# A change to a kernel

A Trainium2 kernel in Tile. Each change is traced through the code before it is run; then its result is given, and at the end why.

## The inputs

From the reference program:

~~~python
D_MODEL = 1024
BATCH = 1
SEQ = 256
DEPTH = 4
N_MIXERS = 3
HD = 64
H_MIX = 12
H_MEM = 4
MIX_W = H_MIX * HD
MEM_W = H_MEM * HD
N_MEM = 256
D_FF = 2816
ROPE_THETA = 10000.0
EPS = 1e-6
NEG = -1e30
FORCE = 1e9
RET_H = 6
RET_DK = 64
RET_DV = 128
RET_CHUNK = 128
DSA_H = 12
IDX_H = 8
IDX_D = 64
DSA_TOPK_MAX = 256
Q_BLK = 128
NSA_H = 12
NSA_G = 4
CMP_L = 32
CMP_S = 16
SLC_L = 64
SLC_N_MAX = 16
WIN = 512
SLC_Q_BLK = 16
N_A = (DEPTH + 2) // 3
N_B = (DEPTH + 1) // 3
N_C = DEPTH // 3
RET_SIZES = [RET_H * RET_DK, RET_H * RET_DK, RET_H * RET_DV, RET_H * RET_DV, MEM_W]
DSA_SIZES = [DSA_H * HD, HD, HD, IDX_H * IDX_D, IDX_D, IDX_H, MEM_W]
NSA_SIZES = [NSA_H * HD] + [NSA_G * HD] * 6 + [NSA_H * 3, MEM_W]
RET_COLS = sum(RET_SIZES)
DSA_COLS = sum(DSA_SIZES)
NSA_COLS = sum(NSA_SIZES)
kernel_name = 'hybrid_interleaved_retention_dsa_nsa_macaron'
_drawn_inputs = setup_inputs
def setup_inputs(seed: int = 0) -> dict:
    key = jax.random.key(seed)
    ks = jax.random.split(key, 24)
    f32 = jnp.float32
    def nrm(k, shape, fan_in):
        return jax.random.normal(k, shape, f32) * (fan_in ** -0.5)
    def gain(k, shape):
        return 1.0 + 0.05 * jax.random.normal(k, shape, f32)
    return {
        'x': jax.random.normal(ks[0], (BATCH, SEQ, D_MODEL), f32),
        'mem': jax.random.normal(ks[1], (BATCH, N_MEM, D_MODEL), f32),
        'ffn_norm': gain(ks[2], (DEPTH, 2, D_MODEL)),
        'ffn_w_gate': nrm(ks[3], (DEPTH, 2, D_MODEL, D_FF), D_MODEL),
        'ffn_w_up': nrm(ks[4], (DEPTH, 2, D_MODEL, D_FF), D_MODEL),
        'ffn_w_down': nrm(ks[5], (DEPTH, 2, D_FF, D_MODEL), D_FF),
        'mix_norm': gain(ks[6], (DEPTH, D_MODEL)),
        'w_out': nrm(ks[7], (DEPTH, MIX_W + MEM_W, D_MODEL), MIX_W + MEM_W),
        'mem_norm': gain(ks[8], (DEPTH, D_MODEL)),
        'mem_w_kv': nrm(ks[9], (DEPTH, D_MODEL, 2 * MEM_W), D_MODEL),
        'mem_qn': gain(ks[10], (DEPTH, HD)),
        'mem_kn': gain(ks[11], (DEPTH, HD)),
        'ret_w_in': nrm(ks[12], (N_A, D_MODEL, RET_COLS), D_MODEL),
        'dsa_w_in': nrm(ks[13], (N_B, D_MODEL, DSA_COLS), D_MODEL),
        'dsa_qn': gain(ks[14], (N_B, HD)),
        'dsa_kn': gain(ks[15], (N_B, HD)),
        'nsa_w_in': nrm(ks[16], (N_C, D_MODEL, NSA_COLS), D_MODEL),
        'nsa_qn': gain(ks[17], (N_C, HD)),
        'nsa_kn': gain(ks[18], (N_C, 3, HD)),
        'nsa_cmp_pos_k': 0.1 * jax.random.normal(ks[19], (N_C, CMP_L, HD), f32),
        'nsa_cmp_pos_v': 0.1 * jax.random.normal(ks[20], (N_C, CMP_L, HD), f32),
        'nsa_cmp_wk': nrm(ks[21], (N_C, CMP_L, HD, HD), CMP_L * HD),
        'nsa_cmp_wv': nrm(ks[22], (N_C, CMP_L, HD, HD), CMP_L * HD),
    }
def setup_inputs(seed=0):
    import zlib
    import numpy as np
    out = dict(_drawn_inputs(seed))
    spreads = {}
    factors = {'mem_norm': 4.438,
     'mem_qn': 5.937,
     'mem_kn': 6.04,
     'dsa_qn': 5.957,
     'dsa_kn': 6.41,
     'nsa_qn': 6.382,
     'nsa_kn': 6.835,
     'nsa_cmp_pos_k': 5.347}
    for name, (base, spread) in spreads.items():
        noise = np.random.default_rng([zlib.crc32(name.encode()), seed]).standard_normal(out[name].shape)
        drawn = base * np.exp(spread * noise) if base else spread * noise
        out[name] = __import__('jax').numpy.asarray(drawn.astype(out[name].dtype))
    for name, factor in factors.items():
        out[name] = (out[name] * factor).astype(out[name].dtype)
    return out
~~~

## The kernel

This version passes the check below. Parts that the changes do not touch are left out, as marked.

~~~python
from contextlib import ExitStack
import numpy as np
import concourse.bass as bass
import concourse.tile as tile
from concourse import mybir
F32 = mybir.dt.float32
F32R = mybir.dt.float32r
BF = mybir.dt.bfloat16
AF = mybir.ActivationFunctionType
OP = mybir.AluOpType
AX = mybir.AxisListType
PSUM = bass.MemoryType.PSUM
DEPTH = 4
NEG = -1.0e30
GONE = -3.0e38
EPS = 1e-6
FFN_ORDER = [("g", 0), ("g", 1), ("g", 2), ("g", 3), ("d", 0), ("g", 4), ("g", 5), ("d", 1),
             ("g", 6), ("g", 7), ("d", 2), ("g", 8), ("g", 9), ("d", 3), ("g", 10), ("d", 5), ("d", 4)]
C_CS, C_TRI, C_GI, C_DK, C_CM, C_ANY, C_CCS, C_BM = 0, 256, 384, 390, 396, 524, 525, 653
C_N = 657
B_ID, B_NEG, B_TRI, B_CMP = 0, 128, 256, 512
B_N = 542
def constants():
    f = np.zeros((128, C_N), np.float32)
    inv = np.float32(10000.0) ** (-np.arange(32, dtype=np.float32) / np.float32(32))
    def cs(pos):
        ang = (pos.astype(np.float32)[:, None] * inv[None, :]).astype(np.float64)
        c, s = np.cos(ang), np.sin(ang)
        return np.concatenate([c, c, -s, s], axis=1)
# ... lines 30 to 33 left out
    f[:60, C_BM:C_BM + 4] = np.tile(np.arange(4), 15)[:, None] == np.arange(4)
# ... lines 35 to 42 left out
    b[:, B_NEG:B_NEG + 128] = np.eye(128) * NEG
    b[:, B_TRI + 128:B_TRI + 256] = p[None, :] > p[:, None]
    for t in range(2):
        b[:, B_CMP + 15 * t:B_CMP + 15 * t + 15] = (31 + 16 * np.arange(15))[None, :] > (p + 128 * t)[:, None]
    return f, b.astype(mybir.dt.np(BF))
HALVES = 9
WAIT = {"rq": 2, "rk": 3, "mq": 1, "dq": 1, "ik": 3, "dk": 4, "iq": 1, "nk": 3, "h": 2, "mkv": 4, "m0": 2, "m1": 1,
        "z": 1, "ck": 3, "cv": 4, "cw": 1, "g": 1}
WARM = 9
A1, A2, A4 = 12, 13, 9
BANKS = {"A": ("A", 4), "B": ("B", 2), "C": ("C", 2)}
CHUNK_DECAY = [float(np.exp(128 * np.log(1.0 - 2.0 ** (-5.0 - h)))) for h in range(6)]
class Net:
    def __init__(self, ctx, tc, a, layers):
        self.tc, self.nc, self.a = tc, tc.nc, a
        self.layers = layers
        def pool(name, **k):
            return ctx.enter_context(tc.tile_pool(name=name, bufs=1, **k))
        self.cp, self.wp, self.ap, self.sp = pool("const"), pool("weights"), pool("act"), pool("small")
        self.ps = pool("psum", space=PSUM)
        self.units, self.raw, self.parts = [], {}, {}
        self.n_fetch = self.n_split = 0
        self.seq, self.due, self.queue, self.rate, self.memkv = [], [], [[], []], 1, {}
        self.st, self.splits = [{}, {}], []
        self.plan()
    def t4(self, shape, name, dt=F32):
        return self.ap.tile(shape, dt, name=name, tag="a4", bufs=A4)
    def t2(self, shape, name, dt=F32):
        return self.ap.tile(shape, dt, name=name, tag="a2", bufs=A2)
    def t1(self, shape, name, dt=F32):
        return self.ap.tile(shape, dt, name=name, tag="a1", bufs=A1)
    def ts(self, n, name):
        if n <= 16:
            return self.sp.tile([128, n], F32, name=name, tag="s16", bufs=40)
        return self.sp.tile([128, n], F32, name=name, tag="s60", bufs=5)
    def bank(self, name, kind):
        tag, bufs = BANKS[kind]
        return self.ps.tile([128, 512], F32, name=name, tag=tag, bufs=bufs)
    def pA(self, name):
        return [self.bank(f"{name}{b}", "A") for b in range(2)]
    def pB(self, name):
        return self.bank(name, "B")
    def pC(self, name):
        return self.bank(name, "C").rearrange("p (a b) -> p a b", a=4)
    def plan(self):
        a = self.a
        def ffn(i, j):
            for kind, u in FFN_ORDER:
                if kind == "g":
                    self.units.append(("w", [a["gu"][i, j, u, 0], a["gu"][i, j, u, 1]], None))
                elif u < 5:
                    self.units.append(("w", [a["dn"][i, j, 2 * u], a["dn"][i, j, 2 * u + 1]], None))
                else:
                    self.units.append(("w", [a["dn"][i, j, 10]], None))
        def memory(i):
            self.units.append(("w", [a["memT"]], None))
            self.units.append(("w", [a["mkv"][i, 0], a["mkv"][i, 1]], i))
            self.seq.append((len(self.units) - 2, 2))
        def both(n):
            self.seq += [(n, 0), (n, 1)]
        for j, i in enumerate(self.layers):
            n = len(self.units)
            ffn(i, 0)
            for u in range(n, len(self.units)):
                both(u)
            if j == 0:
                memory(i)
            kind = i % 3
            names = {0: ["ret"] * 5, 1: ["dsa0", "dsa1", "dsa2", "dsa2"],
                     2: ["nsa0", "nsa1", "nsa2", "nsa0", "nsa0", "nsa3"]}[kind]
            seen = {}
            for n in names:
                u = seen[n] = seen.get(n, -1) + 1
                w = a[n]
                idx = (i // 3, u) if n == "ret" else (u,)
                self.units.append(("w", [w[idx + (0,)], w[idx + (1,)]], None))
                both(len(self.units) - 1)
            if j + 1 < len(self.layers):
                memory(self.layers[j + 1])
            for u in range(2):
                self.units.append(("w", [a["wout"][i, u, 0], a["wout"][i, u, 1]], None))
            n = len(self.units)
            self.seq += [(n - 2, 0), (n - 1, 0), (n - 2, 1), (n - 1, 1)]
            ffn(i, 1)
            for u in range(n, len(self.units)):
                both(u)
    def fetch(self):
# ... lines 130 to 134 left out
        for ap in self.units[u][1]:
            n = ap.shape[1]
            r = self.wp.tile([128, n], F32, name="raw", tag="raw", bufs=3)
# ... lines 138 to 143 left out
    def split(self):
# ... lines 145 to 148 left out
        self.parts[u] = []
        gain = self.units[u][2]
        def quarter(b, r, q):
            n = r.shape[1]
            hi = self.wp.tile([128, n // 2], F32R, name="hi", tag="hi", bufs=HALVES)
            lo = self.wp.tile([128, n // 2], F32R, name="lo", tag="lo", bufs=HALVES)
# ... lines 155 to 169 left out
    def split_some(self, n, upto=-1):
        while self.splits and (n > 0 or self.splits[0][0] <= upto):
            self.splits.pop(0)[1]()
            n -= 1
    def advance(self):
        self.fetch()
        self.split()
    def mm3(self, out, ah, al, bh, bl, start, stop):
        mm = self.nc.tensor.matmul
        mm(out, ah, bh, start=start, stop=False)
        mm(out, ah, bl, start=False, stop=False)
        mm(out, al, bh, start=False, stop=stop)
    def project(self, out, s, u, order=range(8)):
        pr = self.parts[u]
        n = pr[0][0].shape[1] // 2
        order = list(order)
        for i, k in enumerate(order):
            wh, wl = pr[k // 2]
            c = slice(k % 2 * n, k % 2 * n + n)
            self.mm3(out[:, :n], s[0][:, k], s[1][:, k], wh[:, c], wl[:, c], i == 0, i == len(order) - 1)
            if i == 3:
                self.tick()
        return n
    def tick(self):
        due, self.due = self.due, []
        for n, fn in due:
            if n <= 1:
                fn()
            else:
                self.due.append((n - 1, fn))
        self.split_some(1 if len(self.splits) < 9 else 2)
        for q in self.queue:
            for _ in range(self.rate):
                if q:
                    q.pop(0)()
    def later(self, n, fn):
        self.due.append((n, fn))
    def flush(self, t):
        due, self.due = self.due, []
        for _, fn in due:
            fn()
        while self.queue[t]:
            self.queue[t].pop(0)()
    def rsqrt(self, ss, n, mul, add, name, rows=128):
        nc = self.nc
        m = self.ts(n, name + "_m")
        nc.gpsimd.tensor_scalar(m[:rows], ss, mul, add, op0=OP.mult, op1=OP.add)
        r = self.ts(n, name)
        nc.gpsimd.tensor_tensor(r[:rows], m[:rows], self.neghalf[:rows, :n], op=OP.pow)
        return r
    def norm_half(self, t, g, b, st):
        nc = self.nc
        if b == 0:
            st["s"] = (self.ap.tile([128, 8, 128], F32R, name=f"sh{t}", bufs=1),
                       self.ap.tile([128, 8, 128], F32R, name=f"sl{t}", bufs=1))
# ... lines 225 to 235 left out
    def norm_stats(self, t, st):
        nc = self.nc
        scr = self.t4([128, 1024], "scr")
        ss = self.ts(1, "ss")
        nc.scalar.activation(scr, self.X[t], AF.Square, accum_out=ss)
        r = self.rsqrt(ss, 1, 1.0 / 1024, EPS, "rstd")
        rh = self.ts(1, "rh")
        nc.gpsimd.tensor_scalar(rh, r, 0.5, None, op0=OP.mult)
        r2 = self.ts(1, "r2")
        nc.gpsimd.tensor_tensor(r2, r, r, op=OP.mult)
        st["n"] = (st["s"], r, rh, r2)
    def rope(self, dst, src, cs, heads, name, dup=0):
        nc = self.nc
        c, s = cs
        n = heads * 64
        a = (self.t2 if n > 256 else self.t1)([128, heads, 64], name + "_a")
        b = (self.t2 if n > 256 else self.t1)([128, heads, 64], name + "_b")
        shp = [128, heads, 64]
        v = src.rearrange("p (h d) -> p h d", d=64)
        bc = lambda x, w: x[:, None, :].to_broadcast([128, heads, w])
        nc.vector.tensor_mul(a, v, bc(c, 64))
        nc.vector.tensor_mul(b[:, :, :32], v[:, :, 32:], bc(s[:, :32], 32))
        nc.vector.tensor_mul(b[:, :, 32:], v[:, :, :32], bc(s[:, 32:], 32))
        return a, b
    def head_sq(self, src, heads, scale, name):
        nc = self.nc
        n = heads * 64
        sq = (self.t2 if n > 256 else self.t1)([128, heads, 64], name + "_sq")
        nc.scalar.activation(sq.rearrange("p h d -> p (h d)"), src, AF.Square, scale=scale)
        ss = self.ts(heads, name + "_ss")
        nc.vector.tensor_reduce(ss, sq, axis=AX.X, op=OP.add)
        return ss
    def turn(self, dst, srcs, eng, rows=128):
        nc = self.nc
        p = self.pC("pT")
        for k, s in enumerate(srcs):
            nc.tensor.transpose(p[:, k, :rows], s, self.ident[:rows, :rows])
        if eng == "act":
            nc.scalar.activation(dst, p[:, :len(srcs), :rows], AF.Copy)
        else:
            nc.vector.tensor_copy(dst, p[:, :len(srcs), :rows])
    def group(self, nk, heads, mask, scale, values, out, name):
        nc = self.nc
        nh = len(heads)
        m = nh // 2
        nch = nk // 128
        k = {}
        def weights():
            S = k["S"] = self.pA(name + "_s")
            Sv = [x[:, :m * nk].rearrange("p (m k) -> p m k", k=nk) for x in S]
            for b in range(2):
                if mask is not None:
                    n = mask.shape[1]
                    nc.tensor.matmul(Sv[b][:, :, nk - n:], self.cb[:, B_NEG:B_NEG + 128],
                                     mask[:, None, :].to_broadcast([128, m, n]), start=True, stop=True)
                for h in range(b, nh, 2):
                    nc.tensor.matmul(Sv[b][:, h // 2], heads[h][0](), heads[h][1], start=mask is None, stop=True,
                                     skip_group_check=mask is not None)
            mx = self.ts(nh, "mx")
            nb = self.ts(nh, "nb")
            swap = lambda x: x.rearrange("p (m b) -> p b m", b=2)
            P = k["P"] = self.t4([128, nh, nk], name + "_p")
            for b in range(2):
                nc.vector.tensor_reduce(swap(mx)[:, b], Sv[b], axis=AX.X, op=OP.max)
                nc.vector.scalar_tensor_tensor(swap(nb)[:, b], swap(mx)[:, b], -1.0, swap(scale)[:, b],
                                               op0=OP.mult, op1=OP.mult)
                for h in range(b, nh, 2):
                    nc.scalar.activation(P[:, h], Sv[b][:, h // 2], AF.Exp, bias=nb[:, h:h + 1],
                                         scale=scale[:, h:h + 1])
        def products():
            P = k["P"]
            items = [(h, c) for b in range(2) for h in range(b, nh, 2) for c in range(nch)]
            O = k["S"][0][:, :nh * 65].rearrange("p (h d) -> p h d", d=65)
            for g in range(0, len(items), 4):
                it = items[g:g + 4]
                PT = self.t2([128, 4, 128], name + "_pt")
                self.turn(PT[:, :len(it)], [P[:, h, c * 128:(c + 1) * 128] for h, c in it],
                          "act" if (g // 4) % 2 else "dve")
                for j, (h, c) in enumerate(it):
                    nc.tensor.matmul(O[:, h], PT[:, j], values(c, h), start=c == 0, stop=c == nch - 1)
            den = self.ts(nh, "den")
            nc.vector.reciprocal(den, O[:, :, 64])
            out(O, den)
        return weights, products
    def push_groups(self, t, groups):
        q = self.queue[t]
        for i, (w, p) in enumerate(groups):
            q.append(w)
            if i:
                q.append(groups[i - 1][1])
        q.append(groups[-1][1])
    def y_turn(self, t, ops, y, ks):
        nc = self.nc
        if not ops:
            ops["s"] = (self.ap.tile([128, 8, 128], F32R, name=f"sh{t}", bufs=1),
                        self.ap.tile([128, 8, 128], F32R, name=f"sl{t}", bufs=1))
        st = ops["s"]
        p = self.pC("pT")
        for i, k in enumerate(ks):
            nc.tensor.transpose(p[:, i], y[:, k * 128:(k + 1) * 128], self.ident)
        i = 0
        while i < len(ks):
            j = i + 1
            while j < len(ks) and ks[j] == ks[j - 1] + 1:
                j += 1
            d = slice(ks[i], ks[i] + j - i)
            nc.scalar.activation(st[0][:, d], p[:, i:j], AF.Copy)
            nc.vector.tensor_sub(st[1][:, d], p[:, i:j], st[0][:, d].bitcast(F32))
            i = j
    def mem_chain(self):
        for i in self.layers:
            um = yield
            self.mem_kv(i, um, um + 1)
    def mem_kv(self, i, um, uw):
        nc = self.nc
        mh, ml = zip(*self.parts[um])
        kT = self.t2([128, 2, 256], "mkT")
        V = self.t2([128, 2, 4, 65], "mV")
# ... lines 354 to 356 left out
            def __init__(self, tiles, c):
                self.t, self.c = [x.rearrange("p (k m) -> p k m", k=4) for x in tiles], c
            def __getitem__(self, key):
                return self.t[key[1] // 4][:, key[1] % 4, self.c]
        for m in range(2):
# ... lines 362 to 375 left out
            nc.gpsimd.tensor_tensor(k1, k0, rk[:, :, None].to_broadcast([128, 4, 64]), op=OP.mult)
            def turn(k1=k1, c=c):
                pt = self.pC("pT")
                for j in range(2):
                    nc.tensor.transpose(pt[:, j], k1[:, 2 * j:2 * j + 2].rearrange("p h d -> p (h d)"), self.ident)
                nc.scalar.activation(kT[:, :, c], pt[:, :2], AF.Copy, scale=self.mqk[:, i:i + 1])
            self.later(WAIT["mkv"], turn)
            self.tick()
    def mem_query(self, t, i, src, r, y):
        nc = self.nc
        q = self.t1([128, 256], "mq")
        nc.scalar.activation(q, src, AF.Copy, scale=r)
        ss = self.head_sq(src, 4, r, "mq")
        sc = self.rsqrt(ss, 4, 1.0, 64 * EPS, "msc")
        qT = self.t1([128, 2, 128], "mqT")
        self.later(WAIT["mq"], lambda: self.turn(qT, [q[:, :128], q[:, 128:]], "dve"))
        kT, V = self.memkv[i]
        e = lambda h: slice(h % 2 * 64, h % 2 * 64 + 64)
        heads = [(lambda h=h: qT[e(h), h // 2], kT[e(h), h // 2]) for h in range(4)]
        def out(O, den):
            nc.vector.tensor_mul(y[:, 768:].rearrange("p (h d) -> p h d", d=64), O[:, :, :64],
                                 den[:, :, None].to_broadcast([128, 4, 64]))
        return self.group(256, heads, None, sc, lambda c, h: V[:, c, h], out, "mem")
    def retention(self, t, ops, i, nrm):
        nc, L = self.nc, self.L
# ... lines 401 to 403 left out
        que = self.queue[t]
# ... lines 405 to 413 left out
        flat = lambda x: x.rearrange("p h d -> p (h d)")
# ... lines 415 to 423 left out
        qT = self.t2([128, 3, 128], "rqT")
# ... lines 425 to 428 left out
        mem = self.mem_query(t, i, p[:, 256:], r, y)
# ... lines 430 to 433 left out
        kT = self.t2([128, 3, 128], "rkT")
        self.later(WAIT["rk"], lambda: self.turn(kT, [flat(kd[:, 2 * j:2 * j + 2]) for j in range(3)], "act"))
        A = self.t4([128, 2, 3, 128], "rA")
        def inner():
            S = self.pA("rs")
            for b in range(2):
                for h in range(b, 6, 2):
                    e = slice(h % 2 * 64, h % 2 * 64 + 64)
                    nc.tensor.matmul(S[b][:, h // 2 * 128:h // 2 * 128 + 128], kT[e, h // 2], qT[e, h // 2],
                                     start=True, stop=True)
                nc.vector.tensor_mul(A[:, b], S[b][:, :384].rearrange("p (m k) -> p m k", k=128),
                                     cst[:, None, C_TRI:C_TRI + 128].to_broadcast([128, 3, 128]))
# ... lines 446 to 461 left out
        def outer():
            O = self.pA("ro")
# ... lines 464 to 467 left out
                    nc.tensor.matmul(Ov(h), qT[e, h // 2], L["state"][e, h // 2], start=True, stop=False)
# ... lines 469 to 500 left out
        nc.scalar.activation(th, p, AF.Tanh, scale=rh)
        nc.vector.scalar_tensor_tensor(sg[:, 256:], th, 1.0, p, op0=OP.add, op1=OP.mult)
        def last():
            nc.vector.tensor_mul(y[:, 256:768], onf[:, 256:], sg[:, 256:])
            self.y_turn(t, ops, y, [2, 3, 4, 5])
        que += [lambda: self.y_turn(t, ops, y, [6, 7, 0, 1]), last]
    def queries(self, t, p, r, cs, sc, z, qT):
        nc = self.nc
        ss = self.head_sq(p[:, :384], 6, r, "dq")
        rq = self.rsqrt(ss, 6, 1.0, 64 * EPS, "dq")
        nc.gpsimd.tensor_scalar(sc[:, 6 * z:6 * z + 6], rq, r, None, op0=OP.mult)
        q = self.t2([128, 6, 64], "dq")
        a, b = self.rope(None, p[:, :384], cs, 6, "dq")
        nc.vector.tensor_add(q, a, b)
        qt = self.t2([128, 3, 128], "dqT")
        qT.append(qt)
        flat = lambda x: x.rearrange("p h d -> p (h d)")
        self.later(WAIT["dq"], lambda: self.turn(qt, [flat(q[:, 2 * j:2 * j + 2]) for j in range(3)], "act"))
    def dsa(self, t, ops, i, nrm):
        nc, L = self.nc, self.L
        s, r, rh, r2 = nrm
        que = self.queue[t]
        nk = 128 * (t + 1)
        y = self.t4([128, 1024], f"y{t}")
        flat = lambda x: x.rearrange("p h d -> p (h d)")
# ... lines 526 to 539 left out
        ss = self.head_sq(p[:, 64:128], 1, r, "dk")
        rk = self.rsqrt(ss, 1, 1.0 / 64, EPS, "drk")
        rr = self.ts(1, "drr")
        nc.gpsimd.tensor_tensor(rr, rk, r, op=OP.mult)
# ... lines 544 to 547 left out
        nc.gpsimd.tensor_scalar(k, ab(k0), rr, None, op0=OP.mult)
# ... lines 549 to 551 left out
        mem = self.mem_query(t, i, p[:, 200:456], r, y)
# ... lines 553 to 569 left out
        def score(h0):
            S = self.pA("is")
# ... lines 572 to 582 left out
        def select():
            for _ in range(8):
                m8 = self.ts(8, "m8")
                nc.vector.max(m8, acc[:, :nk])
                nc.vector.match_replace(acc[:, :nk], in_to_replace=m8, in_values=acc[:, :nk], imm_value=GONE)
            nc.vector.scalar_tensor_tensor(unsel[:, :nk], acc[:, :nk], GONE,
                                           self.cb[:, B_TRI + 256 - nk:B_TRI + 256],
                                           op0=OP.not_equal, op1=OP.max)
        que += [lambda: score(0), lambda: score(4), select]
        mask = unsel[:, :nk]
        sc = self.ts(12, "dsc")
        qT = []
# ... lines 595 to 599 left out
        steps = [[0, 1, 2, 3], [4, 5, 6, 7], [8, 9, 10, 11]] if t else [list(range(6)), list(range(6, 12))]
        groups = []
        e = lambda h: slice(h % 2 * 64, h % 2 * 64 + 64)
        for hs in steps:
            heads = [(lambda h=h: qT[h // 6][e(h), h % 6 // 2], L["kT"][e(h), :nk]) for h in hs]
            def out(O, den, hs=hs):
                nc.vector.tensor_mul(
                    y[:, hs[0] * 64:hs[-1] * 64 + 64].rearrange("p (h d) -> p h d", d=64), O[:, :, :64],
                    den[:, :, None].to_broadcast([128, len(hs), 64]))
                self.y_turn(t, ops, y, list(range(hs[0] // 2, hs[-1] // 2 + 1)))
            groups.append(self.group(nk, heads, mask, sc[:, hs[0]:hs[-1] + 1], lambda c, h: L["v"][:, c], out, "dsa"))
        que.append(lambda: self.y_turn(t, ops, y, [6, 7]))
        self.push_groups(t, groups)
    def nsa(self, t, ops, i, nrm):
        nc, L = self.nc, self.L
        s, r, rh, r2 = nrm
        que = self.queue[t]
        nk = 128 * (t + 1)
        nb = 15 if t else 7
        nr = 4 * nb
        y = self.t4([128, 1024], f"y{t}")
        flat = lambda x: x.rearrange("p h d -> p (h d)")
        cst = self.cf
        sc = self.ts(12, "nsc")
        qT = []
        Q = lambda h: qT[h // 6][h % 2 * 64:h % 2 * 64 + 64, h % 6 // 2]
        u = yield
        if t == 0:
            L["z"] = [self.t4([128, 16, 15, 4], f"z{c}") for c in "kv"]
            L["cw"] = self.wp.tile([128, 2048], F32, name="raw", tag="raw", bufs=3)
            nc.sync.dma_start(L["cw"], self.a["cw"])
            L["ckT"] = self.ts(60, "ckT")
            L["bd"] = self.t1([128, 4, 64], "bd")
        ckT, bd = L["ckT"], L["bd"]
        cw = L["cw"].rearrange("p (c l e) -> p c l e", c=2, l=16)
        p = self.pB("p2")
        self.project(p, s, u)
        kc = self.t4([128, 2, 4, 2, 64], "kc")
        for c in range(2):
            nc.scalar.activation(kc[:, c], p[:, 256 * c:256 * c + 256].rearrange("p (g o d) -> p g o d", g=4, o=1)
                                 .to_broadcast([128, 4, 2, 64]), AF.Copy, scale=r)
        W = {}
        def blocks(c):
            pt = self.pC("pT")
            for g in range(4):
                nc.tensor.transpose(pt[:, g], kc[:, c, g].rearrange("p a d -> p (a d)"), self.ident)
            for l2 in range(2):
                e = slice(64 * l2, 64 * l2 + 64)
                for half in range(2):
                    m0 = 1 if (half and not t) else 0
                    m1 = 7 if (t and not half) else 8
                    n0 = m0 + 8 * t - half
                    n = m1 - m0
                    src = pt[e].rearrange("p g (m l o) -> p l m g o", l=8, o=2)[:, :, m0:m1, :, l2]
                    pos = self.cpos[c][e, 8 * half:8 * half + 8]
                    nc.vector.tensor_tensor(
                        L["z"][c][e, 8 * half:8 * half + 8, n0:n0 + n], src,
                        pos[:, :, None, None].to_broadcast([64, 8, n, 4]), op=OP.add)
        def conv(c, kv):
            pc = self.pC("pT").rearrange("p a b -> p (a b)")
            for lp in range(16):
                nc.tensor.matmul(pc[:60, :64], L["z"][c][:, lp].rearrange("p n g -> p (n g)"), cw[:, c, lp],
                                 start=lp == 0, stop=lp == 15)
            nc.scalar.activation(kv, pc[:60, :64], AF.Copy)
        def compress_k():
            cm = self.t2([128, 512], "cm")[:60]
            kv, sq, ka, kb, kk = cm[:, :64], cm[:, 128:192], cm[:, 192:256], cm[:, 256:320], cm[:, 320:448]
# ... lines 667 to 676 left out
            nc.vector.tensor_scalar(kk.rearrange("p (a d) -> p a d", a=2),
                                    ka[:, None, :].to_broadcast([60, 2, 64]), rc[:60], None, op0=OP.mult)
        def compress_v():
            vv = self.t1([128, 64], "cv")[:60]
            conv(1, vv)
            nc.vector.tensor_mul(bd[:60], vv[:, None, :].to_broadcast([60, 4, 64]),
                                 cst[:60, C_BM:C_BM + 4, None].to_broadcast([60, 4, 64]))
            self.turn(ckT[:, None, :60], [W["kk"]], "dve", rows=60)
        def cmp_weights():
            S = W["S"] = self.pA("cs")
            Sv = [x[:, :6 * nb].rearrange("p (m n) -> p m n", n=nb) for x in S]
            mx = self.ts(12, "cmx")
            mxv = mx.rearrange("p (m b) -> p b m", b=2)
            for b in range(2):
                nc.tensor.matmul(Sv[b], self.cb[:, B_NEG:B_NEG + 128],
                                 self.cb[:, None, B_CMP + 15 * t:B_CMP + 15 * t + nb].to_broadcast([128, 6, nb]),
                                 start=True, stop=True)
                for h in range(b, 12, 2):
                    e = slice(b * 64, b * 64 + 64)
                    nc.tensor.matmul(Sv[b][:, h // 2], Q(h),
                                     ckT[e, :nr].rearrange("p (n g) -> p g n", g=4)[:, h % 4],
                                     start=False, stop=True, skip_group_check=True)
                nc.vector.tensor_reduce(mxv[:, b], Sv[b], axis=AX.X, op=OP.max)
            D = self.t1([128, 3, nb, 4], "cd")
            for b in range(2):
                for g in range(2):
                    nc.vector.tensor_sub(D[:, :, :, 2 * g + b],
                                         Sv[b].rearrange("p (r g) n -> p g r n", g=2)[:, g],
                                         mx.rearrange("p (r g) -> p g r", g=4)[:, 2 * g + b, :, None]
                                         .to_broadcast([128, 3, nb]))
            nc.gpsimd.tensor_tensor(D, D, sc.rearrange("p (r o g) -> p r o g", r=3, o=1)
                                    .to_broadcast([128, 3, nb, 4]), op=OP.mult)
            P = W["P"] = self.t1([128, 3, nb, 4], "cp")
            nc.scalar.activation(P.rearrange("p r n g -> p (r n g)"), D.rearrange("p r n g -> p (r n g)"), AF.Exp)
            den = W["den"] = self.ts(12, "cden")
            nc.vector.tensor_reduce(den.rearrange("p (r g) -> p r g", g=4), P.rearrange("p r n g -> p r g n"),
                                    axis=AX.X, op=OP.add)
            nc.vector.reciprocal(den, den)
            nc.vector.tensor_mul(den, den, gt[:, :12])
        def cmp_products():
            P, S, den = W["P"], W["S"], W["den"]
            PT = self.t2([128, 3, 128], "cpt")
            pp = self.pC("pT")
            for j in range(3):
                nc.tensor.transpose(pp[:nr, j], P[:, j].rearrange("p n g -> p (n g)"), self.ident)
            nc.scalar.activation(PT[:nr], pp[:nr, :3], AF.Copy)
            for j in range(3):
                nc.tensor.matmul(S[j // 2][:, j % 2 * 256:j % 2 * 256 + 256], PT[:nr, j], flat(bd)[:nr],
                                 start=True, stop=True)
            for b, (h0, n) in enumerate(((0, 8), (8, 4))):
                nc.vector.tensor_mul(y[:, h0 * 64:(h0 + n) * 64].rearrange("p (h d) -> p h d", d=64),
                                     S[b][:, :n * 64].rearrange("p (h d) -> p h d", d=64),
                                     den[:, h0:h0 + n, None].to_broadcast([128, n, 64]))
        self.later(WAIT["z"], lambda: blocks(0))
        self.later(WAIT["z"] + 1, lambda: blocks(1))
        if t:
            self.later(WAIT["ck"], compress_k)
            self.later(WAIT["cv"], compress_v)
        for z in range(2):
            u = yield
            p = self.pB("p1")
            self.project(p, s, u)
            if not z:
                gt = self.ts(36, "gt")
                nc.scalar.activation(gt, p[:, 384:420], AF.Tanh, scale=rh)
                nc.gpsimd.tensor_scalar(gt, gt, 0.5, 0.5, op0=OP.mult, op1=OP.add)
                if not t:
                    nc.gpsimd.tensor_scalar(gt[:, :12], gt[:, :12], cst[:, C_ANY:C_ANY + 1], None, op0=OP.mult)
            self.queries(t, p, r, L["qcs"][t], sc, z, qT)
        que += [lambda: None] * WAIT["cw"] + [cmp_weights, lambda: None, cmp_products]
        u = yield
        if t == 0:
            L["kT"] = self.t4([128, 4, 256], "nkT")
            L["v"] = [self.t2([128, 2, 4, 65], f"nv{c}") for c in "sw"]
            for v in L["v"]:
                nc.gpsimd.memset(v[:, :, :, 64:65], 1.0)
        p = self.pB("p3")
        self.project(p, s, u)
        ss = self.head_sq(p, 8, r, "nk")
        rk = self.rsqrt(ss, 8, 1.0 / 64, EPS, "nrk")
        rr = self.ts(8, "nrr")
        nc.gpsimd.tensor_scalar(rr, rk, r, None, op0=OP.mult)
        k = self.t2([128, 8, 64], "nk")
        for b_ in range(2):
            a, b = self.rope(None, p[:, 256 * b_:256 * b_ + 256], L["kcs"][b_][t], 4, "nk")
            nc.vector.tensor_add(k[:, 4 * b_:4 * b_ + 4], a, b)
        kn = self.t2([128, 8, 64], "nkn")
        nc.gpsimd.tensor_tensor(kn, k, rr[:, :, None].to_broadcast([128, 8, 64]), op=OP.mult)
        self.later(WAIT["nk"], lambda: self.turn(L["kT"][:, :, t * 128:t * 128 + 128],
                                        [flat(kn[:, 2 * j:2 * j + 2]) for j in range(4)], "act"))
        u = yield
        p = self.pB("p4")
        self.project(p, s, u)
        for b_ in range(2):
            nc.scalar.activation(L["v"][b_][:, t, :, :64],
                                 p[:, 256 * b_:256 * b_ + 256].rearrange("p (g d) -> p g d", d=64), AF.Copy, scale=r)
        steps = [[0, 1, 2, 3], [4, 5, 6, 7], [8, 9, 10, 11]] if t else [list(range(6)), list(range(6, 12))]
        mask = self.cb[:, B_TRI + 128:B_TRI + 256]
        groups = []
        done = [False]
        waiting = []
        def turned(ks):
            if done[0]:
                self.y_turn(t, ops, y, ks)
            else:
                waiting.append(ks)
        for hs in steps:
            for b_ in range(2):
                heads = [(lambda h=h: Q(h), L["kT"][h % 2 * 64:h % 2 * 64 + 64, 2 * b_ + h % 4 // 2, :nk]) for h in hs]
                def out(O, den, hs=hs, b_=b_):
                    n = len(hs)
                    w = self.ts(n, "gw")
                    nc.vector.tensor_mul(w, den, gt[:, 12 * (1 + b_) + hs[0]:12 * (1 + b_) + hs[-1] + 1])
                    tmp = self.t2([128, n, 64], "otmp")
                    nc.vector.tensor_mul(tmp, O[:, :, :64], w[:, :, None].to_broadcast([128, n, 64]))
                    yv = y[:, hs[0] * 64:hs[-1] * 64 + 64]
                    nc.gpsimd.tensor_tensor(yv, yv, flat(tmp), op=OP.add)
                    if b_:
                        turned(list(range(hs[0] // 2, hs[-1] // 2 + 1)))
                groups.append(self.group(nk, heads, mask, sc[:, hs[0]:hs[-1] + 1],
                                         lambda c, h, hs=hs, b_=b_: L["v"][b_][:, c, hs[h] % 4], out, "nsa"))
        que += [lambda: None] * WAIT["g"]
        self.push_groups(t, groups)
        u = yield
        p = self.pB("p0")
        self.project(p, s, u)
        done[0] = True
        mem = self.mem_query(t, i, p[:, :256], r, y)
        def rest():
            for ks in waiting:
                self.y_turn(t, ops, y, ks)
        que[2:2] = [mem[0], rest, mem[1]]
        que.append(lambda: self.y_turn(t, ops, y, [6, 7]))
    def cs(self, t):
        c = self.cf[:, C_CS + 128 * t:C_CS + 128 * (t + 1)]
        return c[:, :64], c[:, 64:]
    def layer_consts(self, i):
        nc = self.nc
        kind = i % 3
        self.L = {}
        if kind == 0:
            return
        n = 2 if kind == 1 else 4
        ga = self.t4([128, n, 2, 64], "ga")
        nc.gpsimd.dma_start(ga.rearrange("p a b d -> p (a b d)"), self.a["dgain" if kind == 1 else "ngain"])
        m = 3 if kind == 2 else 2
        tab = self.ap.tile([128, 3, 2, 2, 64], F32, name="tab", bufs=1)
        def table(dst, g, base, rows):
            b = base.rearrange("p (c d) -> p c d", c=2)
            nc.gpsimd.tensor_tensor(dst, b, ga[:rows, g], op=OP.mult)
# ... lines 827 to 842 left out
    def ffn(self, t, g, st):
        nc = self.nc
        H, acc, nd = {}, None, 0
        X = self.X[t]
        for kind, ui in FFN_ORDER:
# ... lines 848 to 850 left out
            if kind == "g":
# ... lines 852 to 858 left out
                hl = H[ui] = self.t2([128, 2, 2, 128], "hT", F32R)
                def turn(h=h, hl=hl):
                    c = self.pC("pT")
                    for k in range(2):
                        nc.tensor.transpose(c[:, k], h[:, k * 128:k * 128 + 128], self.ident)
                    nc.scalar.activation(hl[:, 0], c[:, :2], AF.Copy)
                    nc.vector.tensor_sub(hl[:, 1], c[:, :2], hl[:, 0].bitcast(F32))
# ... lines 866 to 890 left out
    def chain(self, t):
        nc = self.nc
        X = self.X[t]
# ... lines 894 to 918 left out
    def run(self):
        nc, a = self.nc, self.a
        cp = self.cp
        self.X = [cp.tile([128, 1024], F32, name=f"x{t}") for t in range(2)]
        self.cf = cp.tile([128, C_N], F32, name="cf")
        self.cb = cp.tile([128, B_N], BF, name="cb")
        self.ident = cp.tile([128, 128], F32, name="ident")
        self.gains = cp.tile([128, 16, 8], F32, name="gains")
        self.neghalf = cp.tile([128, 12], F32, name="neghalf")
# ... lines 928 to 930 left out
        warm = cp.tile([128, 512], BF, name="warm")
# ... lines 932 to 950 left out
        mq = cp.tile([128, 2, 4], F32, name="mqk")
        nc.gpsimd.dma_start(mq.rearrange("p a b -> p (a b)"), a["mqk"])
        late = []
        def memory():
            self.mqk = cp.tile([128, 4], F32, name="mqkp")
            nc.gpsimd.tensor_tensor(self.mqk, mq[:, 0], mq[:, 1], op=OP.mult)
            self.rmem = []
            for m in range(2):
                x = self.t4([128, 1024], "memx")
                nc.gpsimd.dma_start(x, a["mem"][m * 128:(m + 1) * 128])
                ss = self.ts(1, "memss")
                nc.scalar.activation(x, x, AF.Square, accum_out=ss)
                mm = self.ts(1, "memm")
                nc.gpsimd.tensor_scalar(mm, ss, 1.0 / 1024, EPS, op0=OP.mult, op1=OP.add)
                r = cp.tile([128, 1], F32, name=f"rmem{m}")
                nc.gpsimd.tensor_tensor(r, mm, self.neghalf[:, :1], op=OP.pow)
                self.rmem.append(r)
        seen = -1
        for n, (u, t) in enumerate(self.seq):
# ... lines 970 to 979 left out
            if n == 10:
                memory()
def units_of(w, cols):
    lead = w.shape[:-2]
    n = w.shape[-1] // cols
    z = w.reshape(lead + (2, 4, 128, n, cols))
    m = len(lead)
    z = z.transpose(tuple(range(m)) + (m + 3, m, m + 2, m + 1, m + 4))
    return z.reshape(lead + (n, 2, 128, 4 * cols))
# ... lines 989 to 992 left out
    mem = g("mem").reshape(256, 1024)
# ... lines 994 to 1002 left out
    qn, kn = g("mem_qn"), g("mem_kn")
# ... lines 1004 to 1007 left out
    cols = np.concatenate([np.arange(0, 512), np.arange(512, 768), np.arange(2304, 2560), np.arange(768, 2304)])
# ... lines 1009 to 1015 left out
    q, kc, vc, ks, vs, kw, vw, ga, qm = np.split(w, np.cumsum([768] + [256] * 6 + [36])[:8], axis=1)
# ... lines 1017 to 1031 left out
    def gain_rows(rows):
        r = np.concatenate([np.concatenate([x, x[32:], x[:32]]) for x in rows])
        return np.broadcast_to(r[None], (128, r.shape[0]))
    out["dgain"] = gain_rows([g("dsa_qn")[0], g("dsa_kn")[0]])
    nk = g("nsa_kn")[0]
    out["ngain"] = gain_rows([g("nsa_qn")[0], nk[1], nk[2], nk[0]])
    cw = np.stack([g("nsa_cmp_wk")[0], g("nsa_cmp_wv")[0]])
# ... lines 1039 to 1044 left out
def build(nc, arrays, layers=range(DEPTH)):
    a = {n: nc.dram_tensor(n, v.shape, mybir.dt.from_np(v.dtype), kind="ExternalInput").ap()
         for n, v in arrays.items()}
    a["out"] = nc.dram_tensor("out", (256, 1024), F32, kind="ExternalOutput").ap()
    with tile.TileContext(nc) as tc:
        with ExitStack() as ctx:
            Net(ctx, tc, a, list(layers)).run()
def kernel(**inputs):
    import concourse.bacc as bacc
    from concourse.bass_utils import run_bass_kernel_spmd
    arrays = layout(inputs)
    nc = bacc.Bacc("TRN2", target_bir_lowering=False, num_devices=1)
    build(nc, arrays)
    r = run_bass_kernel_spmd(nc, [arrays], core_ids=[0])
    return r.results[0]["out"].reshape(1, 256, 1024)
~~~

## The check

Each version is built for the chip and then run in the instruction-level simulator with its race detector on. The run must end, and the outputs must be finite and agree with the reference within bounds. A version can fail by a data race, a semaphore race, a deadlock, NaN or inf, wrong values, a read of memory that it has not written, or a refusal by the build. The simulator fills memory that was never written with NaN and refuses most reads of bytes that still belong to an earlier tile. Tile gives a tile its slot at its first write; tiles of one tag take their slots in the order in which the code first writes them, while other ready work may be reordered; a deadlock over slots is found when the kernel is built. The race detector takes semaphore waits and drains, with what follows from them, as order. Queue order serves between TensorE's matmuls and transposes, except in the row-tile case below; on another engine it does not order a compute instruction's write after an earlier compute instruction's read, whatever the distance. It also counts as data races, when nothing orders them, two engines on one PSUM bank and 32-partition quadrant, reads included; two matmuls from different row tiles of one tiling mode into one bank and quadrant; and two Pool instructions in which different Q7 cores both read or both write the same 16 partitions, the cores being counted from each operand's start partition. A wait on an engine's compute instruction covers its earlier compute instructions. Most reads of SBUF or PSUM bytes last written under another tensor's name are refused, padding included.

## Change 1, to the kernel above

~~~diff
--- before.py
+++ after.py
@@ -47,7 +47,8 @@
     return f, b.astype(mybir.dt.np(BF))
 HALVES = 9
 WAIT = {"rq": 2, "rk": 3, "mq": 1, "dq": 1, "ik": 3, "dk": 4, "iq": 1, "nk": 3, "h": 2, "mkv": 4, "m0": 2, "m1": 1,
-        "z": 1, "ck": 3, "cv": 4, "cw": 1, "g": 1}
+        "z": 1, "ck": 3, "cv": 4, "g": 2}
+CMPAT, MEMAT = (1, 1), (1, 2)
 WARM = 9
 A1, A2, A4 = 12, 13, 9
 BANKS = {"A": ("A", 4), "B": ("B", 2), "C": ("C", 2)}
@@ -109,7 +110,7 @@
                 memory(i)
             kind = i % 3
             names = {0: ["ret"] * 5, 1: ["dsa0", "dsa1", "dsa2", "dsa2"],
-                     2: ["nsa0", "nsa1", "nsa2", "nsa0", "nsa0", "nsa3"]}[kind]
+                     2: ["nsa0", "nsa0", "nsa0", "nsa1", "nsa2", "nsa3"]}[kind]
             seen = {}
             for n in names:
                 u = seen[n] = seen.get(n, -1) + 1
@@ -620,17 +621,11 @@
         y = self.t4([128, 1024], f"y{t}")
         flat = lambda x: x.rearrange("p h d -> p (h d)")
         cst = self.cf
-        sc = self.ts(12, "nsc")
-        qT = []
-        Q = lambda h: qT[h // 6][h % 2 * 64:h % 2 * 64 + 64, h % 6 // 2]
         u = yield
         if t == 0:
             L["z"] = [self.t4([128, 16, 15, 4], f"z{c}") for c in "kv"]
             L["cw"] = self.wp.tile([128, 2048], F32, name="raw", tag="raw", bufs=3)
             nc.sync.dma_start(L["cw"], self.a["cw"])
-            L["ckT"] = self.ts(60, "ckT")
-            L["bd"] = self.t1([128, 4, 64], "bd")
-        ckT, bd = L["ckT"], L["bd"]
         cw = L["cw"].rearrange("p (c l e) -> p c l e", c=2, l=16)
         p = self.pB("p2")
         self.project(p, s, u)
@@ -638,6 +633,10 @@
         for c in range(2):
             nc.scalar.activation(kc[:, c], p[:, 256 * c:256 * c + 256].rearrange("p (g o d) -> p g o d", g=4, o=1)
                                  .to_broadcast([128, 4, 2, 64]), AF.Copy, scale=r)
+        if t == 0:
+            L["ckT"] = self.ts(60, "ckT")
+            L["bd"] = self.t1([128, 4, 64], "bd")
+        ckT, bd = L["ckT"], L["bd"]
         W = {}
         def blocks(c):
             pt = self.pC("pT")
@@ -682,6 +681,99 @@
             nc.vector.tensor_mul(bd[:60], vv[:, None, :].to_broadcast([60, 4, 64]),
                                  cst[:60, C_BM:C_BM + 4, None].to_broadcast([60, 4, 64]))
             self.turn(ckT[:, None, :60], [W["kk"]], "dve", rows=60)
+        self.later(WAIT["z"], lambda: blocks(0))
+        self.later(WAIT["z"] + 1, lambda: blocks(1))
+        if t:
+            self.later(WAIT["ck"], compress_k)
+            self.later(WAIT["cv"], compress_v)
+        u = yield
+        if t == 0:
+            L["kT"] = self.t4([128, 4, 256], "nkT")
+            L["v"] = [self.t2([128, 2, 4, 65], f"nv{c}") for c in "sw"]
+            for v in L["v"]:
+                nc.gpsimd.memset(v[:, :, :, 64:65], 1.0)
+        p = self.pB("p3")
+        self.project(p, s, u)
+        ss = self.head_sq(p, 8, r, "nk")
+        rk = self.rsqrt(ss, 8, 1.0 / 64, EPS, "nrk")
+        rr = self.ts(8, "nrr")
+        nc.gpsimd.tensor_scalar(rr, rk, r, None, op0=OP.mult)
+        k = self.t2([128, 8, 64], "nk")
+        for b_ in range(2):
+            a, b = self.rope(None, p[:, 256 * b_:256 * b_ + 256], L["kcs"][b_][t], 4, "nk")
+            nc.vector.tensor_add(k[:, 4 * b_:4 * b_ + 4], a, b)
+        kn = self.t2([128, 8, 64], "nkn")
+        nc.gpsimd.tensor_tensor(kn, k, rr[:, :, None].to_broadcast([128, 8, 64]), op=OP.mult)
+        self.later(WAIT["nk"], lambda: self.turn(L["kT"][:, :, t * 128:t * 128 + 128],
+                                        [flat(kn[:, 2 * j:2 * j + 2]) for j in range(4)], "act"))
+        u = yield
+        p = self.pB("p4")
+        self.project(p, s, u)
+        for b_ in range(2):
+            nc.scalar.activation(L["v"][b_][:, t, :, :64],
+                                 p[:, 256 * b_:256 * b_ + 256].rearrange("p (g d) -> p g d", d=64), AF.Copy, scale=r)
+        sc = self.ts(12, "nsc")
+        qT = []
+        Q = lambda h: qT[h // 6][h % 2 * 64:h % 2 * 64 + 64, h % 6 // 2]
+        mask = self.cb[:, B_TRI + 128:B_TRI + 256]
+        state = {"done": False, "turns": [], "seen": set()}
+        def turned(ks):
+            if state["done"]:
+                self.y_turn(t, ops, y, ks)
+            else:
+                state["turns"] += ks
+        def add(O, w, h0, n):
+            yv = y[:, h0 * 64:(h0 + n) * 64]
+            y3 = yv.rearrange("p (h d) -> p h d", d=64)
+            wb = w[:, :, None].to_broadcast([128, n, 64])
+            if h0 not in state["seen"]:
+                state["seen"].add(h0)
+                nc.vector.tensor_mul(y3, O, wb)
+            else:
+                tmp = (self.t2 if n > 4 else self.t1)([128, n, 64], "otmp")
+                nc.vector.tensor_mul(tmp, O, wb)
+                nc.gpsimd.tensor_tensor(yv, yv, flat(tmp), op=OP.add)
+        def attention(parts, full):
+            heads, cols = [], []
+            for b_, h0, n in parts:
+                for h in range(h0, h0 + n):
+                    heads.append((lambda h=h: Q(h), L["kT"][h % 2 * 64:h % 2 * 64 + 64, 2 * b_ + h % 4 // 2, :nk]))
+                    cols.append((b_, h % 4))
+            if len(parts) == 1:
+                scl = sc[:, parts[0][1]:parts[0][1] + parts[0][2]]
+            else:
+                scl = self.ts(len(heads), "nsc2")
+                n = 0
+                for b_, h0, m in parts:
+                    nc.gpsimd.tensor_copy(scl[:, n:n + m], sc[:, h0:h0 + m])
+                    n += m
+            def out(O, den):
+                w = self.ts(len(heads), "gw")
+                n = 0
+                for b_, h0, m in parts:
+                    g0 = 12 * (1 + b_) + h0
+                    nc.vector.tensor_mul(w[:, n:n + m], den[:, n:n + m], gt[:, g0:g0 + m])
+                    add(O[:, n:n + m, :64], w[:, n:n + m], h0, m)
+                    n += m
+                if full:
+                    turned(full)
+            return self.group(nk, heads, mask, scl, lambda c, h: L["v"][cols[h][0]][:, c, cols[h][1]], out, "nsa")
+        def cmp_products():
+            P, S, den = W["P"], W["S"], W["den"]
+            PT = self.t2([128, 3, 128], "cpt")
+            pp = self.pC("pT")
+            for j in range(3):
+                nc.tensor.transpose(pp[:nr, j], P[:, j].rearrange("p n g -> p (n g)"), self.ident)
+            nc.scalar.activation(PT[:nr], pp[:nr, :3], AF.Copy)
+            for j in range(3):
+                nc.tensor.matmul(S[j // 2][:, j % 2 * 256:j % 2 * 256 + 256], PT[:nr, j], flat(bd)[:nr],
+                                 start=True, stop=True)
+            for b, (h0, n) in enumerate(((0, 8), (8, 4))):
+                tmp = self.t2([128, n, 64], "ctmp")
+                nc.vector.tensor_mul(tmp, S[b][:, :n * 64].rearrange("p (h d) -> p h d", d=64),
+                                     den[:, h0:h0 + n, None].to_broadcast([128, n, 64]))
+                yv = y[:, h0 * 64:(h0 + n) * 64]
+                nc.gpsimd.tensor_tensor(yv, yv, flat(tmp), op=OP.add)
         def cmp_weights():
             S = W["S"] = self.pA("cs")
             Sv = [x[:, :6 * nb].rearrange("p (m n) -> p m n", n=nb) for x in S]
@@ -713,25 +805,6 @@
                                     axis=AX.X, op=OP.add)
             nc.vector.reciprocal(den, den)
             nc.vector.tensor_mul(den, den, gt[:, :12])
-        def cmp_products():
-            P, S, den = W["P"], W["S"], W["den"]
-            PT = self.t2([128, 3, 128], "cpt")
-            pp = self.pC("pT")
-            for j in range(3):
-                nc.tensor.transpose(pp[:nr, j], P[:, j].rearrange("p n g -> p (n g)"), self.ident)
-            nc.scalar.activation(PT[:nr], pp[:nr, :3], AF.Copy)
-            for j in range(3):
-                nc.tensor.matmul(S[j // 2][:, j % 2 * 256:j % 2 * 256 + 256], PT[:nr, j], flat(bd)[:nr],
-                                 start=True, stop=True)
-            for b, (h0, n) in enumerate(((0, 8), (8, 4))):
-                nc.vector.tensor_mul(y[:, h0 * 64:(h0 + n) * 64].rearrange("p (h d) -> p h d", d=64),
-                                     S[b][:, :n * 64].rearrange("p (h d) -> p h d", d=64),
-                                     den[:, h0:h0 + n, None].to_broadcast([128, n, 64]))
-        self.later(WAIT["z"], lambda: blocks(0))
-        self.later(WAIT["z"] + 1, lambda: blocks(1))
-        if t:
-            self.later(WAIT["ck"], compress_k)
-            self.later(WAIT["cv"], compress_v)
         for z in range(2):
             u = yield
             p = self.pB("p1")
@@ -743,70 +816,27 @@
                 if not t:
                     nc.gpsimd.tensor_scalar(gt[:, :12], gt[:, :12], cst[:, C_ANY:C_ANY + 1], None, op0=OP.mult)
             self.queries(t, p, r, L["qcs"][t], sc, z, qT)
-        que += [lambda: None] * WAIT["cw"] + [cmp_weights, lambda: None, cmp_products]
-        u = yield
-        if t == 0:
-            L["kT"] = self.t4([128, 4, 256], "nkT")
-            L["v"] = [self.t2([128, 2, 4, 65], f"nv{c}") for c in "sw"]
-            for v in L["v"]:
-                nc.gpsimd.memset(v[:, :, :, 64:65], 1.0)
-        p = self.pB("p3")
-        self.project(p, s, u)
-        ss = self.head_sq(p, 8, r, "nk")
-        rk = self.rsqrt(ss, 8, 1.0 / 64, EPS, "nrk")
-        rr = self.ts(8, "nrr")
-        nc.gpsimd.tensor_scalar(rr, rk, r, None, op0=OP.mult)
-        k = self.t2([128, 8, 64], "nk")
-        for b_ in range(2):
-            a, b = self.rope(None, p[:, 256 * b_:256 * b_ + 256], L["kcs"][b_][t], 4, "nk")
-            nc.vector.tensor_add(k[:, 4 * b_:4 * b_ + 4], a, b)
-        kn = self.t2([128, 8, 64], "nkn")
-        nc.gpsimd.tensor_tensor(kn, k, rr[:, :, None].to_broadcast([128, 8, 64]), op=OP.mult)
-        self.later(WAIT["nk"], lambda: self.turn(L["kT"][:, :, t * 128:t * 128 + 128],
-                                        [flat(kn[:, 2 * j:2 * j + 2]) for j in range(4)], "act"))
-        u = yield
-        p = self.pB("p4")
-        self.project(p, s, u)
-        for b_ in range(2):
-            nc.scalar.activation(L["v"][b_][:, t, :, :64],
-                                 p[:, 256 * b_:256 * b_ + 256].rearrange("p (g d) -> p g d", d=64), AF.Copy, scale=r)
-        steps = [[0, 1, 2, 3], [4, 5, 6, 7], [8, 9, 10, 11]] if t else [list(range(6)), list(range(6, 12))]
-        mask = self.cb[:, B_TRI + 128:B_TRI + 256]
-        groups = []
-        done = [False]
-        waiting = []
-        def turned(ks):
-            if done[0]:
-                self.y_turn(t, ops, y, ks)
+            h = 6 * z
+            que += [lambda: None] * WAIT["g"]
+            if t:
+                gs = [attention([(0, h, 4)], None), attention([(1, h, 4)], None),
+                      attention([(0, h + 4, 2), (1, h + 4, 2)], [3, 4, 5] if z else None)]
             else:
-                waiting.append(ks)
-        for hs in steps:
-            for b_ in range(2):
-                heads = [(lambda h=h: Q(h), L["kT"][h % 2 * 64:h % 2 * 64 + 64, 2 * b_ + h % 4 // 2, :nk]) for h in hs]
-                def out(O, den, hs=hs, b_=b_):
-                    n = len(hs)
-                    w = self.ts(n, "gw")
-                    nc.vector.tensor_mul(w, den, gt[:, 12 * (1 + b_) + hs[0]:12 * (1 + b_) + hs[-1] + 1])
-                    tmp = self.t2([128, n, 64], "otmp")
-                    nc.vector.tensor_mul(tmp, O[:, :, :64], w[:, :, None].to_broadcast([128, n, 64]))
-                    yv = y[:, hs[0] * 64:hs[-1] * 64 + 64]
-                    nc.gpsimd.tensor_tensor(yv, yv, flat(tmp), op=OP.add)
-                    if b_:
-                        turned(list(range(hs[0] // 2, hs[-1] // 2 + 1)))
-                groups.append(self.group(nk, heads, mask, sc[:, hs[0]:hs[-1] + 1],
-                                         lambda c, h, hs=hs, b_=b_: L["v"][b_][:, c, hs[h] % 4], out, "nsa"))
-        que += [lambda: None] * WAIT["g"]
-        self.push_groups(t, groups)
+                gs = [attention([(0, h, 6)], None), attention([(1, h, 6)], [3, 4, 5] if z else None)]
+            if z:
+                gs.insert(CMPAT[t], (cmp_weights, cmp_products))
+            self.push_groups(t, gs)
         u = yield
         p = self.pB("p0")
         self.project(p, s, u)
-        done[0] = True
+        state["done"] = True
         mem = self.mem_query(t, i, p[:, :256], r, y)
-        def rest():
-            for ks in waiting:
-                self.y_turn(t, ops, y, ks)
-        que[2:2] = [mem[0], rest, mem[1]]
-        que.append(lambda: self.y_turn(t, ops, y, [6, 7]))
+        k = min(MEMAT[t], len(que))
+        que[k:k] = mem
+        que.append(lambda: self.y_turn(t, ops, y, [6, 7, 0, 1]))
+        que.append(lambda: self.y_turn(t, ops, y, [2]))
+        if state["turns"]:
+            que.append(lambda: self.y_turn(t, ops, y, state["turns"]))
     def cs(self, t):
         c = self.cf[:, C_CS + 128 * t:C_CS + 128 * (t + 1)]
         return c[:, :64], c[:, 64:]
~~~

### Trace

1. The diff, hunk by hunk.
 - `WAIT` drops "cw" and "g" becomes 2; `CMPAT, MEMAT = (1, 1), (1, 2)` are new.
 - `plan`: the nsa names become nsa0, nsa0, nsa0, nsa1, nsa2, nsa3.
 - `sc`, `qT`, `Q` move below the p4 projection. `ckT` (tag s60) and `bd` (tag a1) are created after kc.
 - The `blocks` and `compress_*` calls move up, followed by the p3 block (nkT, nv, kn) and the p4 block.
 - Helpers `add` and `attention` are new and `turned` is rewritten: y columns, "nsc2" and "gw" (s16), "otmp" (a2 or a1).
 - `cmp_products` now makes "ctmp" (a2) and adds it to y on Pool.
 - Groups are pushed per z, with the cmp pair inserted at `CMPAT[t]`.
 - The mem pair goes in at `MEMAT[t]`, and two final y_turn entries follow, with a third only if `state["turns"]` is not empty.

2. Unit order. Do weights still match projections? nsa0 is counted by `seen`, so u = 0, 1, 2 are consumed by p2, p3, p4, as before. nsa1 and nsa2 then feed z = 0 and 1, and nsa3 feeds p0. The generator has six yields in that order, so they match.

3. Is "cw" still read? The printed `WAIT["cw"]` use is deleted by the diff. `qT`, `Q` and `sc` are defined before their first printed uses in `queries` and `attention`. `gt` is assigned at z = 0 and read only in queued closures. Each name is bound in time.

4. kT timing. Is nkT filled before scores read it? p3 at t=1 does `later(3)`. The ticks are the one after p3 t1 (3 to 2), the one inside p4 t0's projection (2 to 1) and the one after p4 t0 (runs). The first t=1 group is pushed only after nsa1 t1, so the turn precedes it in code. The query turn, `later(1)`, runs at the next tick before the queues, and two None entries lead the group. Tile's dependency tracking supplies the semaphores.

5. compress_k and compress_v for t=1 run 3 and 4 ticks after p2 t1, so `ckT` and `bd` are written before `cmp_weights`, pushed only at z = 1. For t=0 the queue contains 2 None, 4 entries for z=0's two groups, then 2 None, then w(A) before `cmp_weights`. Pops occur one per tick at the printed initial rate. With pushes starting after nsa1 t0, t=0's `cmp_weights` falls well after compress_v, due four ticks after p2 t1.

6. Group shapes. For t=1 there are 4 heads, m = 2, nk = 256: 2*256 = 512 columns, one 2 KiB bank. For t=0 there are 6 heads, m = 3, nk = 128: 384 columns. The mixed group (0,h+4,2),(1,h+4,2) has global heads 10, 11, 10, 11 at local 0, 1, 2, 3, so parity agrees with bank b and each bank keeps one row half. O takes 4*65 = 260 or 6*65 = 390 columns. These fit.

7. Operand legality. `nc.gpsimd.tensor_tensor(yv, yv, flat(tmp))` has all operands in SBUF. `tensor_mul(tmp, S[b]..., den...)` has one PSUM input on the Vector engine. `nc.gpsimd.tensor_copy(scl, sc)` is SBUF to SBUF. The rule in the Trainium skill's PSUM page that GpSimd cannot touch PSUM is met.

8. First writes of y. Formerly `cmp_products` wrote all of y[:, 0:768] by `tensor_mul`, with no read. Now that write is an accumulate:
 `yv = y[:, h0 * 64:(h0 + n) * 64]`, `nc.gpsimd.tensor_tensor(yv, yv, flat(tmp), op=OP.add)`.
 Its two trips are h0=0, n=8 (columns 0 to 511) and h0=8, n=4 (columns 512 to 767). The question is whether every one of those columns was initialised by `add` beforehand.

9. t=0 by hand. z=0: `[(0,0,6)]` is the first with h0=0, so it writes heads 0 to 5 (columns 0 to 383). `[(1,0,6)]` adds. z=1: gs = [(0,6,6), cmp, (1,6,6)]. `push_groups` gives w0, w1, p0, w2, p1, p2. p0 writes heads 6 to 11 (columns 384 to 767) fresh; p1 = `cmp_products` then adds over 0 to 767. All are initialised, and (1,6,6) adds afterwards. The t=0 order is sound.

10. t=1 by hand. z=0: (0,0,4) writes columns 0 to 255; (1,0,4) adds; the mixed group with h0=4 writes 256 to 383 on its first part and adds on the second. `seen` = {0, 4}.
 z=1, h=6: gs before insertion is A = (0,6,4), B = (1,6,4), C = (0,10,2)+(1,10,2). `gs.insert(CMPAT[1]=1, ...)` gives A, cmp, B, C. The queue is w(A), w(cmp), p(A), w(B), p(cmp), w(C), p(B), p(C).
 p(A) writes heads 6 to 9, columns 384 to 639. p(cmp) then reads y[:, 512:768]. Columns 640 to 767, heads 10 and 11, are first written in p(C), three entries later.

11. Does anything else fill y1 columns 640 to 767 first? The mem pair writes `y[:, 768:]` only. `y_turn` reads y. No memset of y is printed in `nsa`. `y` is a fresh t4 tile named y1. `flush` pops in list order, and inserting mem does not swap p(cmp) with p(C). Tile keeps C's write behind the earlier read of the same bytes, so reordering cannot rescue it. The read touches 128 columns of float32 on all 128 partitions that no instruction wrote under this tile. The a4 slots rotate among 9, so they still hold an earlier tile's bytes.

12. A second effect in the same place: h0=10 is not in `seen` at p(C), so `tensor_mul(y3, O, wb)` overwrites the compressed branch for heads 10 and 11. That alone would give wrong finite values, but the read comes first.

13. Slots. Could PSUM tag A (4 tiles, two per group) deadlock at build from mem at position 1 or 2? Pairs of both queues interleave in the earlier version too, and the flush point and the sends lie in left-out lines of `chain` and `run`, so no cycle can be shown. For a4, z frees after the t=1 convolutions, before most of the P tiles, so pressure there falls. For a2, two ctmp tiles are short-lived.

14. Weighing. The t=1 `cmp_products` read of unwritten y columns 640 to 767 is certain on every schedule. The overwrite comes later, and a slot deadlock is only possible. The forecast is that the simulator will refuse the read.

Verdict before the run: it reads memory that it has not written, or goes out of bounds (chance of passing: 3 in 100).

### Result

The version read memory that it had not written, or went out of bounds.

~~~text
RuntimeError: Attempt to read data for sbuf tensor y1_10119 (id: 1790) accessed memory that's potentially conflicting with
  - kc_10217 (line 70, 
~~~

## Trying a fix

Steps 10 to 12 found this fault. The message's y1_10119 is the t=1 `y` whose columns 640 to 767 `cmp_products` reads before the (0,10,2) part writes them; kc_10217 is an earlier owner of a4 bytes. The message is cut there. Heads 10 and 11 must precede cmp, and the turning group follow it.

~~~diff
--- before.py
+++ after.py
@@ -49,5 +49,5 @@
 WAIT = {"rq": 2, "rk": 3, "mq": 1, "dq": 1, "ik": 3, "dk": 4, "iq": 1, "nk": 3, "h": 2, "mkv": 4, "m0": 2, "m1": 1,
         "z": 1, "ck": 3, "cv": 4, "g": 2}
-CMPAT, MEMAT = (1, 1), (1, 2)
+CMPAT, MEMAT = (1, 2), (1, 2)
 WARM = 9
 A1, A2, A4 = 12, 13, 9
@@ -820,6 +820,6 @@
             que += [lambda: None] * WAIT["g"]
             if t:
-                gs = [attention([(0, h, 4)], None), attention([(1, h, 4)], None),
-                      attention([(0, h + 4, 2), (1, h + 4, 2)], [3, 4, 5] if z else None)]
+                gs = [attention([(0, h, 4)], None), attention([(0, h + 4, 2), (1, h + 4, 2)], None),
+                      attention([(1, h, 4)], [3, 4, 5] if z else None)]
             else:
                 gs = [attention([(0, h, 6)], None), attention([(1, h, 6)], [3, 4, 5] if z else None)]
~~~

At t=1, z=1 the products now run as heads 6 to 9, heads 10 and 11, cmp, then the second branch of heads 6 to 9 with the turn. Every column is written before cmp adds, and columns 3 to 5 are turned only after it. Group sizes and tile counts stay the same. The remaining risk is a slot deadlock on tag A around the inserted mem pair, which left-out flush lines influence; a pass is likelier. Chance of passing: 77 in 100.

The patched version passed the check.

The run confirms the order in the simulator; the patched version was not run on a chip. It cures the fault and gives up cmp's place directly behind heads 6 to 9 at t=1.

"Must precede" holds only while `cmp_products` just adds; a `tensor_mul` into the unwritten columns would also serve, if 10 were put into `seen` so that the (0,10,2) part adds instead of overwriting. "Columns 3 to 5" are 128-wide blocks, columns 384 to 767. The deadlock risk rested on left-out lines. The reorder at z=0 was not tested alone. `seen` still keys on `h0` only.

## Why change 1 failed

The deciding rule, that most reads of memory never written and of bytes still belonging to an earlier tile are refused, is the stated check's. Before the change `cmp_products` stood ahead of all nsa groups in the queue and filled columns 0 to 767 of `y` by `tensor_mul`, without reading them, so every later add found written bytes.

On a chip (not run) the stale sum would itself be discarded, since p(C) does `tensor_mul(y3, O, wb)` for heads 10 and 11. That overwrite also discards their compressed branch, so by the code the output would be wrong.

The trace in hindsight. The forecast was right. Step 10 decided it by running the t=1 queue by hand; its order, the gap of three entries and columns 640 to 767 all recount correctly. Step 12's second fault is real by the code, though not run. The patched version lacks it, because the fresh write of heads 10 and 11 now comes before cmp adds.

Step 13 is false where it says "pressure there falls": `compress_v`, the last reader of `z`, is due four ticks after p2 t=1 in both orders, before any nsa attention group is pushed, so no fall follows. That step also left slot deadlock open on unseen lines of `chain` and `run`. The result settles it for the failing version: a deadlock over slots is found at the build, and the refused read came from the simulator, after the build had ended. The pass settles it for the patched version too. Step 3 is false where it says that `gt` is read only in queued closures: the `tensor_scalar(gt, gt, ...)` lines at z = 0 read it at once, though after its assignment, so the name is still bound in time.

To carry over. When a writer that initialised a whole accumulator becomes an adder and first-write duty passes to several queued closures, expand the queue for each t and list the columns written before every add. Check too that all parts with one `h0` cover the same heads and that no two ranges overlap in part, or key `seen` by head; and that no other writer fills a range which `seen` does not yet list.
